# A change to a kernel

A Trainium2 kernel in Tile. Each change is traced through the code before it is run; then its result is given, and at the end why.

## The inputs

From the reference program:

~~~python
D_MODEL = 1024
BATCH = 1
SEQ = 1024
DEPTH = 2
N_A_LAYERS = DEPTH // 2
N_B_LAYERS = DEPTH - N_A_LAYERS
S5_GROUP = 16
S5_GROUPS = D_MODEL // S5_GROUP
S5_STATE = 64
DT_MIN = 0.001
DT_MAX = 0.1
SB_HEADS = 16
SB_HEAD_DIM = D_MODEL // SB_HEADS
Q_BLOCK = 128
D_FF = 4 * D_MODEL
DEEPNORM_ALPHA = (2.0 * DEPTH) ** 0.25
DEEPNORM_BETA = (8.0 * DEPTH) ** -0.25
LN_EPS = 1e-5
kernel_name = "s5_stickbreaking_yoco_deepnorm"
~~~

The reference program's inputs, by name, type and shape:

~~~text
x: float32 [1, 1024, 1024]
s5_w_in: float32 [1, 1024, 1024]
s5_lambda_re: float32 [1, 64, 64]
s5_lambda_im: float32 [1, 64, 64]
s5_b_re: float32 [1, 64, 64, 16]
s5_b_im: float32 [1, 64, 64, 16]
s5_c_re: float32 [1, 64, 16, 64]
s5_c_im: float32 [1, 64, 16, 64]
s5_d: float32 [1, 1024]
s5_log_step: float32 [1, 64]
s5_w_glu: float32 [1, 1024, 1024]
s5_b_glu: float32 [1, 1024]
s5_w_out: float32 [1, 1024, 1024]
sb_w_kv: float32 [1024, 2048]
sb_w_q: float32 [1, 1024, 1024]
sb_w_out: float32 [1, 1024, 1024]
mlp_w1: float32 [2, 1024, 4096]
mlp_b1: float32 [2, 4096]
mlp_w2: float32 [2, 4096, 1024]
mlp_b2: float32 [2, 1024]
ln_mix_g: float32 [2, 1024]
ln_mix_b: float32 [2, 1024]
ln_mlp_g: float32 [2, 1024]
ln_mlp_b: float32 [2, 1024]
~~~

## The kernel

This version passes the check below. Parts that the changes do not touch are left out, as marked.

~~~python
import math
from contextlib import ExitStack
import concourse.bass as bass
import concourse.tile as tile
from concourse import mybir
from concourse.masks import make_identity
from concourse._compat import with_exitstack
F32 = mybir.dt.float32
F32R = mybir.dt.float32r
AF = mybir.ActivationFunctionType
ALU = mybir.AluOpType
PSUM = bass.MemoryType.PSUM
DRAM = bass.MemoryType.DRAM
P = 128
D = 1024
S = 1024
KD = D // P
FF = 4096
NG = 64
NST = 64
GH = 16
T8 = 8
NC = S // T8
HEADS = 16
HD = 64
HF = 512
ALPHA = 4.0 ** 0.25
EPS = 1e-5
LAG = 2
NP = FF // P // 2
CH = 4
TWO_PI = 2.0 * math.pi
# ... lines 33 to 35 left out
MAGIC = 1.5 * 2.0 ** 23
PI_IN = 3.1415925
GELU_C = math.sqrt(2.0 / math.pi)
GELU_A = 0.044715
@with_exitstack
def trunk(ctx, tc, A, out):
    nc = tc.nc
    act, dve, pool, pe, dma = nc.scalar, nc.vector, nc.gpsimd, nc.tensor, nc.sync
    cst = ctx.enter_context(tc.tile_pool(name="cst", bufs=1))
    drp = ctx.enter_context(tc.tile_pool(name="drp", bufs=1, space=DRAM))
    acts = ctx.enter_context(ExitStack())
    actp = acts.enter_context(tc.tile_pool(name="actp", bufs=4))
    def mkpool(st, name, bufs, space=None, side=None):
        kw = {"space": space} if space is not None else {}
        if side:
            kw["side"] = side
        return st.enter_context(tc.tile_pool(name=name, bufs=bufs, reuse_waits="tile", **kw))
    ident = cst.tile([P, P], F32, name="ident")
    make_identity(nc, ident)
    ones = cst.tile([P, 1], F32, name="ones")
    dve.memset(ones, 1.0)
    warm = cst.tile([P, 1], F32, name="warm")
    act.copy(warm, ones)
    nhalf = cst.tile([P, 1], F32, name="nhalf")
    dve.memset(nhalf, -0.5)
    bglu = cst.tile([P, KD], F32, name="bglu")
    b1s = [cst.tile([P, FF // P], F32, name=f"b1_{l}") for l in range(2)]
    def load_biases():
        dma.dma_start(bglu, A["b_glu"])
        for l in range(2):
            dma.dma_start(b1s[l], A["b1"][l])
    x2_d = drp.tile([S, D], F32, name="x2_d")
    x_d = [drp.tile([S, D], F32, name=f"xm{l}_d") for l in range(2)]
    h_d = drp.tile([NP, 7, P, HF], F32, name="h_d")
    v_d = drp.tile([HEADS, KD, P, P], F32R, name="v_d")
    o_d = drp.tile([2, D, S], F32, name="o_d")
    class Act:
        def __init__(self, pl, tag, name):
            self.t = [pl.tile([P, KD // 2, S], F32R, tag=tag, name=f"{name}{q}") for q in range(2)]
        def __getitem__(self, i):
            k = i[1]
            q = (k.start if isinstance(k, slice) else k) // 4
            k = slice(k.start - 4 * q, k.stop - 4 * q) if isinstance(k, slice) else k - 4 * q
            return self.t[q][(i[0], k) + tuple(i[2:])]
    def act_tiles(pl, tag, name):
        return [Act(pl, tag, f"{name}_{x}") for x in "hl"]
    def half(h):
        return slice(h * HF, (h + 1) * HF)
    def tok(t):
        return slice(t * P, (t + 1) * P)
    def dense_fm(ps, w, xa, ks=range(KD), hs=(0, 1)):
        for k in ks:
            wh, wl = w[k]
            for h in hs:
                pe.matmul(ps[h], wh, xa[0][:, k, half(h)], start=(k == 0), stop=False)
            for h in hs:
                pe.matmul(ps[h], wh, xa[1][:, k, half(h)], start=False, stop=False)
            for h in hs:
                pe.matmul(ps[h], wl, xa[0][:, k, half(h)], start=False, stop=(k == KD - 1))
    def dense_tm(ps, xa, t, ws, ks=range(KD)):
        for k in ks:
            wh, wl = ws[k]
            pe.matmul(ps, xa[0][:, k, tok(t)], wh, start=(k == 0), stop=False)
            pe.matmul(ps, xa[0][:, k, tok(t)], wl, start=False, stop=False)
            pe.matmul(ps, xa[1][:, k, tok(t)], wh, start=False, stop=(k == KD - 1))
    def split(hi, lo, src):
        act.copy(hi, src)
        dve.tensor_sub(lo, src, hi)
    def load_w(pl, src, name, cols=D, raw=None, tag="w"):
        out = []
        for c in range(cols // HF):
            t = pl.tile([P, 2, HF], F32R, tag=tag, name=f"w_{name}{c}")
            r = raw
            if r is None:
                r = raws[-1].tile([P, HF], F32, tag="raw", name=f"r_{name}{c}")
                dma.dma_start(r, src[:, c] if len(src.shape) == 3 else src[:, half(c)])
            split(t[:, 0], t[:, 1], r)
            out.append((t[:, 0], t[:, 1]))
        return out
    raws = []
    class Slots:
        def __init__(self, pools):
            self.pools, self.n = pools, 0
        def load(self, src, name):
            return load_w(self.next(), src, name)
        def next(self):
            self.n += 1
            return self.pools[(self.n - 1) % len(self.pools)]
        def of(self, src, name):
            return load_w(self.next(), None, name, HF, src)[0]
    def rows2(w, j, cols):
        return w[2 * j * P:2 * (j + 1) * P, cols].rearrange("(a p) f -> p a f", p=P)
    def flat(ws):
        return sum(ws, [])
    def by_k(w):
        return [tuple(v[:, tok(q)] for v in c) for c in w for q in range(HF // P)]
    def bcast(pl, src, name, tag=None):
        t = pl.tile([P, D], F32, tag=tag or name, name=name)
        dma.dma_start(t, src.to_broadcast([P, D]))
        return t
    class LayerNorm:
        def __init__(self, pl, y, g, b, nm, last=False, dst=None):
            self.pl, self.y, self.g, self.b, self.nm, self.last, self.dst = pl, y, g, b, nm, last, dst
            self.st = pl.tile([P, 2, 6], F32, tag="bnst", name=f"st{nm}", bufs=4)
        def stats(self, *hs):
            for h in hs or (0, 1):
                dve.bn_stats(self.st[:, h], self.y[:, half(h)])
        def center(self):
            pl, y, nm = self.pl, self.y, self.nm
            mv = pl.tile([P, 2], F32, tag="bnmv", name=f"mv{nm}", bufs=4)
            dve.bn_aggr(mv, self.st)
            ve = pl.tile([P, 2], F32, tag="bnve", name=f"ve{nm}", bufs=4)
            dve.tensor_scalar(ve[:, 0:1], mv[:, 1:2], EPS, None, op0=ALU.add)
            dve.tensor_scalar(ve[:, 1:2], mv[:, 0:1], -1.0, None, op0=ALU.mult)
            self.rs = pl.tile([P, 1], F32, tag="bnrs", name=f"rs{nm}", bufs=4)
            pool.tensor_tensor(self.rs, ve[:, 0:1], nhalf, op=ALU.pow)
            for c in self.parts():
                act.activation(y[:, c], y[:, c], AF.Identity, bias=ve[:, 1:2])
        def parts(self):
            return [half(0), half(1)] if self.last else [slice(0, D)]
        def scale(self):
            y = self.y
            for c in self.parts():
                dve.scalar_tensor_tensor(y[:, c], y[:, c], self.rs, self.g[:, c], op0=ALU.mult, op1=ALU.mult)
                dve.tensor_add(y[:, c], y[:, c], self.b[:, c])
                if self.dst is not None:
                    dma.dma_start(self.dst[:, c], y[:, c])
    def transpose(psp, tag, y, kq, nm):
        pt = psp.tile([P, 4, P], F32, tag=tag, name=f"pt{nm}")
        for k in range(4):
            pe.transpose(pt[:, k], y[:, tok(kq * 4 + k)], ident)
        return pt
    def transpose_split(psp, tag, y, t, xa, nm):
        for kq in range(2):
            pt = transpose(psp, tag, y, kq, f"{nm}_{t}{kq}")
            ks = slice(kq * 4, kq * 4 + 4)
            split(xa[0][:, ks, tok(t)], xa[1][:, ks, tok(t)], pt)
    class XOps:
        def __init__(self, pl, nm):
            self.nm, self.t2 = nm, {}
            self.op = {n_: self.two(pl, "act", n_) for n_ in ("B11", "B21", "B22")}
            self.ring = pl.tile([P, 2, 4, HF], F32, tag="act", name=f"{nm}ring")
        def two(self, pl, tag, n_):
            t = pl.tile([P, 2, KD // 2, HF], F32R, tag=tag, name=f"{self.nm}{n_}")
            return t[:, 0], t[:, 1]
        def put(self, psp, tag, n_, src, t):
            pt = psp.tile([P, 4, P], F32, tag=tag, name=f"pt{self.nm}{n_}{t}")
            for k in range(4):
                pe.transpose(pt[:, k], src[:, tok(k)], ident)
            h_, l_ = [v[:, :, tok(t % 4)] for v in self.op[n_]]
            split(h_, l_, pt)
        def first(self, psp, tag, y, t):
            for n_, h in (("B11", 0), ("B21", 1)):
                self.put(psp, tag, n_, y[t][:, half(h)], t)
        def more(self, tp_, tag):
            for n_ in ("T1", "T2", "T3", "T4"):
                self.op[n_] = self.two(tp_, tag, n_)
        def sums(self, y, t):
            a0, a1, b0, b1 = [y[t - 4 * j][:, half(h)] for j in (1, 0) for h in range(2)]
            dve.tensor_sub(a0, a0, b0)
            t2 = self.t2[t] = raws[-1].tile([P, HF], F32, tag="raw", name=f"{self.nm}t2{t}")
            dve.tensor_add(t2, a0, b1)
            dve.tensor_sub(b0, b1, b0)
            dve.tensor_sub(a1, t2, a1)
        def second(self, psp, tag, y, t):
            self.put(psp, tag, "B22", y[t][:, half(1)], t)
        def third(self, psp, tag, y, t):
            self.put(psp, tag, "T1", y[t - 4][:, half(0)], t)
            self.put(psp, tag, "T2", self.t2.pop(t), t)
            self.put(psp, tag, "T3", y[t][:, half(0)], t)
            self.put(psp, tag, "T4", y[t - 4][:, half(1)], t)
    gT = None
    glu, wbs = ExitStack(), ExitStack()
    with ExitStack() as ph:
# ... lines 210 to 215 left out
        NQ = 32
        def small(nm, shape=(P, NQ)):
            return pr.tile(list(shape), F32, tag=nm, name=nm)
        lr, li, ls = small("lr"), small("li"), small("ls")
        x_in = {}
        def load_x(k, h):
            x_in[k, h] = xp.tile([P, HF], F32, tag="xraw", name=f"xr{k}{h}")
            dma.dma_start(x_in[k, h], A["xT"][tok(k), half(h)])
        xs_ = ExitStack()
        xp = mkpool(xs_, "s5x", 6, side="right")
        rws = ExitStack()
        raws.append(mkpool(rws, "s5r", 3, side="right"))
        raw0 = raws[-1].tile([P, HF], F32, tag="raw", name="r_win000")
        dma.dma_start(raw0, A["w_in"][tok(0), half(0)])
        load_x(0, 0)
        for t_, n_ in ((ls, "ls"), (li, "li"), (lr, "lr")):
            dma.dma_start(t_, A[n_])
        load_x(0, 1)
        i32 = sp.tile([32, 32], F32, name="i32")
        dve.tensor_copy(i32, ident[0:32, 0:32])
        dsk = sp.tile([32, NG], F32, name="dsk")
        Dm = [sp.tile([P, 4, P], F32, name=f"Dm{x}") for x in range(1)]
        VTs = [sp.tile([P, 4, T8 + 1, GH], F32, name=f"VT{x}") for x in range(2)]
# ... lines 239 to 247 left out
        pool.tensor_tensor(dt, ec, ls, op=ALU.pow)
# ... lines 249 to 264 left out
        NS = 8
# ... lines 266 to 286 left out
        def cmul(o, a, b, n):
            u, w = t1[:, :n], t2[:, :n]
            dve.tensor_mul(u, a[0], b[0])
            dve.tensor_mul(w, a[1], b[1])
            dve.tensor_sub(o[0], u, w)
            dve.tensor_mul(u, a[0], b[1])
            dve.tensor_mul(w, a[1], b[0])
            dve.tensor_add(o[1], u, w)
        def bcn(x, n):
            return [v.unsqueeze(1).to_broadcast([P, n, NQ]) for v in x]
# ... lines 297 to 325 left out
        X1 = sp.tile([P, 8, 2, NQ], F32, name="X1")
        X2 = sp.tile([P, 8, 2, NQ], F32, name="X2")
        Q1 = sp.tile([P, 9, 2, NQ], F32, name="Q1")
        Q2 = sp.tile([P, 9, 2, NQ], F32, name="Q2")
        M8 = sp.tile([P, 2, NQ], F32, name="M8")
        for dst, srcs in ((X1, (pw[0], pw[1])), (X2, (npwi, pw[0])), (Q1, (pf[0], npfi)), (Q2, (npfi, npfr))):
# ... lines 332 to 334 left out
        TA = [sp.tile([P, 8, NQ], F32, name=f"TA{x}") for x in range(2)]
        TB = [sp.tile([P, 16, NQ], F32, name=f"TB{x}") for x in range(2)]
# ... lines 337 to 344 left out
        u_sb = [up_.tile([P, 32, T8, GH], F32, tag="u", name=f"u{n}") for n in range(2)]
        def load_w_in(n, k, raw=None):
            return load_w(wp, A["w_in"][tok(k), half(n)], f"win{n}{k}", HF, raw)[0]
        def u_mm(ps, w, k, j):
            pe.matmul(ps, xT[0][:, k, tok(j)], w[0], start=(k == 0), stop=False)
            pe.matmul(ps, xT[0][:, k, tok(j)], w[1], start=False, stop=False)
            pe.matmul(ps, xT[1][:, k, tok(j)], w[0], start=False, stop=(k == KD - 1))
        pbs = {}
        def load_bc(n):
            if n not in pbs:
                pbs[n] = sp.tile([P, 4, 4, GH], F32, tag="pb", name=f"pb{n}", bufs=2)
                dma.dma_start(pbs[n], A["s5bc"][n])
        def u_out(n, j, ps):
            act.copy(u_sb[n][:, :, j], ps.rearrange("p (g h) -> p g h", h=GH))
        with ExitStack() as ph2:
            psa = mkpool(ph2, "psa", 8, PSUM)
            ps = [psa.tile([P, HF], F32, tag="u", name=f"pa{j}") for j in range(T8)]
# ... lines 362 to 385 left out
        def outer_tables(i):
# ... lines 387 to 390 left out
            cc = tp.tile(sh, F32, tag="cc", name=f"cc{i}", bufs=1)
            sc = tp.tile(sh, F32, tag="sc", name=f"sc{i}", bufs=1)
            x1 = tp.tile(sh, F32, tag="ox", name=f"ox1{i}", bufs=1)
            x2 = tp.tile(sh, F32, tag="tv", name=f"ox2{i}", bufs=1)
# ... lines 395 to 402 left out
            for hh in range(2):
                r = slice(hh * 64, hh * 64 + 64)
                pair = []
                for tag, src in (("C", cc), ("S", sc)):
                    t_ = tp.tile([P, 4, NC], F32, tag=tag, name=f"{tag}{i}{hh}", bufs=2)
# ... lines 408 to 412 left out
        class Half:
            def __init__(self, n):
                self.n, self.i, self.hh = n, n // 2, n % 2
                self.nm = f"_{n}"
                self.qs = slice(self.i * 4, self.i * 4 + 4)
                self.g0 = 4 * n
            def t(self, tag, shape=(P, 4, NC), bufs=1):
                return tp.tile(list(shape), F32, tag=tag, name=f"{tag}{self.nm}", bufs=bufs)
            def coef(self, tabs, m):
                sh = [P, 4, m, GH]
                return [v[:, 0:m, self.hh, self.qs].rearrange("p m q -> p q m") for v in tabs], sh
            def v_pre(self):
                xx, sh = self.coef((X1, X2), T8)
                self.xx = [v[:, :, ::-1].unsqueeze(3).to_broadcast(sh) for v in xx]
                self.bb = [pbs[self.n][:, x].unsqueeze(2).to_broadcast(sh) for x in (0, 1)]
                self.tv = self.t("tv", sh)
                pool.tensor_mul(self.tv, self.xx[1], self.bb[1])
            def w_pre(self):
                qq, sh = self.coef((Q1, Q2), 9)
                self.qq = [v.unsqueeze(3).to_broadcast(sh) for v in qq]
                self.cc = [pbs[self.n][:, x].unsqueeze(2).to_broadcast(sh) for x in (2, 3)]
                self.tw = self.t("tw", sh)
                pool.tensor_mul(self.tw, self.qq[1], self.cc[1])
            def v_coef(self):
                self.VT = VTs[self.hh]
                v = self.VT[:, :, 0:T8]
                dve.tensor_mul(v, self.xx[0], self.bb[0])
                dve.tensor_add(v, v, self.tv)
            def v_trans(self):
                pv = ps1.tile([P, 4, P], F32, tag="pv", name=f"pv{self.nm}")
                for q in range(4):
                    pe.transpose(pv[:, q], self.VT[:, q, 0:T8].rearrange("p j h -> p (j h)"), ident)
                self.V, self.Vs = self.t("V"), self.t("Vs")
                act.copy(self.V, pv)
                act.copy(self.Vs[:, :, 0:64], pv[:, :, 64:128])
                act.mul(self.Vs[:, :, 64:128], pv[:, :, 0:64], -1.0)
            def w_coef(self):
                WW = self.WW = self.t("WW", (P, 4, 9, GH), 2)
                dve.tensor_mul(WW, self.qq[0], self.cc[0])
                dve.tensor_add(WW, WW, self.tw)
            def skip(self):
                self.di = self.t("di", (32, 4, 32))
                pool.tensor_mul(self.di, i32.unsqueeze(1).to_broadcast([32, 4, 32]),
                                dsk[:, self.g0:self.g0 + 4].unsqueeze(2).to_broadcast([32, 4, 32]))
            def kern(self):
                pk = ps1.tile([32, 4, P], F32, tag="pv", name=f"pk{self.nm}")
                VT, WW = self.VT, self.WW
# ... lines 460 to 471 left out
            def u_trans(self):
                pu = ps1.tile([P, 4, P], F32, tag="pv", name=f"pU{self.nm}")
                for q in range(4):
                    pe.transpose(pu[:, q], u_sb[self.n // 8][:, (self.g0 + q) % 32].rearrange("p j h -> p (j h)"), ident)
                self.U = self.t("U", bufs=2)
                act.copy(self.U, pu)
            def into(self):
                p1 = ps1.tile([P, 4, NC], F32, tag="p12", name=f"p1{self.nm}")
                p2 = ps1.tile([P, 4, NC], F32, tag="p12", name=f"p2{self.nm}")
# ... lines 481 to 485 left out
                R = self.R = self.t("R")
# ... lines 487 to 490 left out
            def scan(self):
                R = self.R
                c = 4 * self.i
                for q in range(4):
                    dve.tensor_tensor_scan(out=R[:, q], data0=M8[:, self.hh, c + q:c + q + 1].to_broadcast([P, NC]),
                                           data1=R[:, q], initial=0.0, op0=ALU.mult, op1=ALU.add)
                self.Rc = self.t("Rc")
                self.Rs = tp.tile([P, 4, NC], F32, tag="v2", name=f"Rs{self.nm}")
                pool.memset(self.Rc[:, :, 0:1], 0.0)
                pool.memset(self.Rs[:, :, 0:1], 0.0)
                pool.tensor_mul(self.Rs[:, :, 1:], R[:, :, 0:NC - 1], self.S[:, :, 0:NC - 1])
                dve.tensor_mul(self.Rc[:, :, 1:], R[:, :, 0:NC - 1], self.C[:, :, 0:NC - 1])
            def y_mm(self):
                py = self.py = ps1.tile([P, T8, 4, GH], F32, tag="py", name=f"py{self.nm}")
                for q in range(4):
                    pe.matmul(py[:, :, q], self.U[:, q], self.D[:, q], start=True, stop=False)
                    pe.matmul(py[:, :, q], self.Rc[:, q], self.WW[:, q, 1:9].rearrange("p m h -> p (m h)"),
                              start=False, stop=False)
                    pe.matmul(py[:, :, q], self.Rs[:, q], self.W2[:, q].rearrange("p m h -> p (m h)"),
                              start=False, stop=True)
                s_ = self.s = self.t("gs", (P, T8, 4, GH))
                act.activation(s_, py, AF.Square)
            def gelu1(self):
                dve.scalar_tensor_tensor(self.s, self.s, 1.0 / GELU_A, self.py, op0=ALU.add, op1=ALU.mult)
                act.activation(self.s, self.s, AF.Tanh, scale=GELU_C * GELU_A)
            def gelu2(self):
                if self.hh == 0:
                    zts[self.i] = self.t("zt", (P, T8, 8, GH), bufs=3)
                f = lambda v: v.rearrange("p j q h -> p j (q h)")
                dve.scalar_tensor_tensor(f(zts[self.i][:, :, 4 * self.hh:4 * self.hh + 4]), f(self.s), 1.0, f(self.py),
                                         op0=ALU.add, op1=ALU.mult)
        def z_out(i):
            for jq in range(2):
                pz = psu.tile([P, 4, NC], F32, tag="u", name=f"pz{i}{jq}")
                for j in range(4):
                    pe.transpose(pz[:, j], zts[i][:, jq * 4 + j].rearrange("p g h -> p (g h)"), ident)
                hi, lo = [v[:, i, half(jq)].rearrange("p (j c) -> p j c", j=4) for v in gT]
                act.mul(hi, pz, 0.5)
                dve.scalar_tensor_tensor(lo, pz, 0.5, hi, op0=ALU.mult, op1=ALU.subtract)
        def stage_b(js):
            for j in js:
                ps = psu.tile([P, HF], F32, tag="u", name=f"pb{j}")
                for k in range(KD):
                    u_mm(ps, w_b[k], k, j)
                    yield
                u_out(1, j, ps)
        wg, pg = {}, {}
        def glu_w(f):
            wg[f] = by_k(wsl.load(A["w_glu"][f], f"glu{f}"))
        def glu_ps(f):
            pl, tag = ((ps1, "p12"), (ps1, "pv"), (ps1, "py"), (psu, "u"))[f % 4]
            pg[f] = [pl.tile([P, HF], F32, tag=tag, name=f"pg{f}{h}") for h in range(2)]
        def glu_ahead():
            for f in range(2):
                glu_ps(f)
                for k in range(KD - 1):
                    dense_fm(pg[f], wg[f], gT, [k])
                    yield
        tabs, zts = {}, {}
        NH = 2 * KD
        NE = 6
        GS = (6, 1, 1, 1, 0), (3, 2, 0, 0, 0)
        FS = (2,1,1,1,1)
        H = [Half(n) for n in range(NH)]
# ... lines 555 to 558 left out
        for n in range(-3, NH + 1):
# ... lines 560 to 563 left out
            def fill(i):
                if n < NE:
                    for _ in range(FS[i]):
                        next(bunits, None)
                elif n >= NH - 1:
                    for _ in range(GS[n - NH + 1][i]):
                        next(gunits, None)
# ... lines 571 to 611 left out
            if n >= NE:
                if zwait:
                    z_out(zwait.pop(0))
            if cur:
                cur.gelu2()
# ... lines 617 to 620 left out
    def proj_ln(ph, wk, load1, xa, xo, xd, y_load, g_src, b_src, nm, y_tiles, ahead, pre={}, kd=0):
        cp = mkpool(ph, f"{nm}c", 1)
# ... lines 623 to 627 left out
        late, nxt, lns = [], [], {}
        def add(t, py, n):
            ys = y_tiles[t][:, half(n)]
            dve.scalar_tensor_tensor(ys, ys, ALPHA, py, op0=ALU.mult, op1=ALU.add)
        def norm(t):
            lns[t] = LayerNorm(cp, y_tiles[t], g, b, f"{nm}{t}", t == 7, xd[tok(t)])
            lns[t].stats()
            lns[t].center()
        def trans():
            if late:
                t = late.pop(0)
                xo.first(pst, "t", y_tiles, t)
        for n in range(2):
            for ts in (range(4), range(4, 8)) if n == 0 else (range(4), (4, 5), (6, 7)):
                pys = {t: pre[t] if n == 0 and t in pre else psy.tile([P, HF], F32, tag="y", name=f"{nm}py{n}{t}")
                       for t in ts}
                if n == 0 or ts[0]:
                    for j in range(KD // 2):
                        for t in ts:
                            k0 = kd if n == 0 and t in pre else 0
                            dense_tm(pys[t], xa, t, wk, range(max(k0, 2 * j), 2 * j + 2))
                        if ts[0] and n == 0:
                            nxt += load1(j)
                        if n == 1:
# ... lines 652 to 659 left out
                    for t in ts if n else ():
                        norm(t)
                    if n and ts[0] == 4:
                        for t in ts:
                            lns[t].scale()
                else:
                    for t in ts:
                        dense_tm(pys[t], xa, t, wk)
                        add(t, pys[t], n)
                        norm(t)
                        lns[t].scale()
                        late.append(t)
                        if len(late) > LAG:
                            trans()
            wk = nxt
        return [lns[t].scale for t in (6, 7)]
    PROD = ("M1", "M5", "M6", "M3", "M7", "M2", "M4")
    XOP = {"M1": "B11", "M5": "T1", "M6": "T2", "M3": "B22", "M7": "T3", "M2": "B21", "M4": "T4"}
    def w1_src(l, p, i, j):
        return A["w1"][l, 2 * p + i][:, half(j)]
    def mlp_up(l, xo, y_tiles, w1, nm, ypool, tpool, tag, wb, uside, rest, down):
# ... lines 681 to 684 left out
        def bank(p, m):
            c = "A" if m in ("M1", "M6", "M7", "M4") else "C" if m in ("M5", "M3") else "B"
            if (p, c) not in banks:
                banks[p, c] = (psA if c == "A" else psX).tile([P, HF], F32, tag="p", name=f"{nm}{c}{p}")
            return banks[p, c]
        def prod(p, m, w):
            ps_, (xh, xl) = bank(p, m), xo.op[XOP[m]]
            first = m in ("M1", "M5", "M2")
            for k, (wh, wl) in enumerate(by_k([w])):
                pe.matmul(ps_, wh, xh[:, k], start=first and k == 0, stop=False, skip_group_check=True)
                pe.matmul(ps_, wh, xl[:, k], start=False, stop=False, skip_group_check=True)
                pe.matmul(ps_, wl, xh[:, k], start=False, stop=k == 3, skip_group_check=True)
        xo.more(tpool, tag)
        raw, sums, tmp, hs = {}, {}, {}, {}
        IJ = ((0, 0), (0, 1), (1, 0), (1, 1))
        def load_raw(p):
            for q, (i, j) in enumerate(IJ):
                raw[p, i, j] = xo.ring[:, p % 2, q]
                dma.dma_start(raw[p, i, j], w1_src(l, p, i, j))
        load_raw(0)
        load_raw(1)
        EA = 4
        kp = []
        def early(q):
            p, m = q // 2, "M1" if q % 2 == 0 else "M2"
            prod(p, m, w1[q])
            if m == "M2":
                if not p % 2:
                    kp.append(wb.tile([P, 2, HF], F32, tag="w", name=f"{nm}kM2{p}"))
                tmp[p, m] = kp[-1][:, p % 2]
                act.copy(tmp[p, m], bank(p, m))
        def w_early(q, pl):
            w1.append(load_w(pl, w1_src(l, q // 2, 0, q % 2), f"{nm}1_{q}", HF)[0])
        early(0)
        xo.third(psX, "p", y_tiles, 4)
        rest[0]()
        w_early(4, wb)
        w_early(5, wb)
        early(1)
        rest[1]()
        xo.third(psX, "p", y_tiles, 5)
        early(2)
        w_early(6, wa)
        early(3)
        w_early(7, wa)
        xo.sums(y_tiles, 6)
        xo.second(psX, "p", y_tiles, 6)
        early(4)
        xo.sums(y_tiles, 7)
        xo.third(psX, "p", y_tiles, 6)
        early(5)
        early(6)
        xo.second(psX, "p", y_tiles, 7)
        xo.third(psX, "p", y_tiles, 7)
        early(7)
        ypool.close()
        down.room()
# ... lines 742 to 745 left out
        def operand(p, m):
# ... lines 747 to 749 left out
            else:
                src = raws[-1].tile([P, HF], F32, tag="raw", name=f"{nm}s{m}{p}")
                if m == "M5":
                    dve.tensor_add(src, r(2, 1), r(2, 2))
                elif m == "M6":
                    dve.scalar_tensor_tensor(src, sums[p, "M5"], -1.0, r(1, 1), op0=ALU.mult, op1=ALU.subtract)
                elif m == "M3":
                    dve.tensor_sub(src, r(1, 2), sums[p, "M6"])
# ... lines 758 to 761 left out
        def keep(p, m):
            t = tmp[p, m] = mp.tile([P, HF], F32, tag="m", name=f"{nm}k{m}{p}")
            act.copy(t, bank(p, m))
        def finish(p, n_, src, sign, i):
            h = hs[p, n_]
            act.activation(h, src, AF.Relu, bias=b1s[l][:, 2 * p + i:2 * p + i + 1], scale=sign)
            act.activation(h, h, AF.Square)
        def h_new(p, n_):
            hs[p, n_] = hp.tile([P, HF], F32, tag="h", name=f"{nm}h{n_}{p}")
            return hs[p, n_]
        def store(p, n_, q):
            pool.dma_start(h_d[p, q], hs[p, n_])
        def add(p, n_, a, b, op=ALU.add):
            dve.tensor_tensor(h_new(p, n_), a, b, op=op)
# ... lines 776 to 786 left out
                def s1():
                    add(p, "s1", hs[p, "A21"], hs[p, "A22"])
                    store(p, "s1", 1)
# ... lines 790 to 798 left out
                def s23():
                    h_new(p, "s2")
                    dve.scalar_tensor_tensor(hs[p, "s2"], hs[p, "s1"], -1.0, hs[p, "A11"], op0=ALU.mult,
                                             op1=ALU.subtract)
                    store(p, "s2", 2)
                    add(p, "s3", hs[p, "A11"], hs[p, "A21"])
                    store(p, "s3", 4)
                def s4():
                    add(p, "s4", hs[p, "A12"], hs[p, "s2"], ALU.subtract)
                    store(p, "s4", 3)
# ... lines 809 to 814 left out
        LA = 2
        NSTEPS = len(steps)
# ... lines 817 to 846 left out
    class Down:
        HQ = {"M1": 0, "M5": 1, "M6": 2, "M3": 3, "M7": 4, "M2": 5, "M4": 6}
        ORDER = ("M1", "M2", "M5", "M6", "M3", "M7", "M4")
        PARTS = ((0, 0), (1, 0), (0, 1), (1, 1))
        def __init__(self, l, nm, xd, wb, last, then=None):
            self.l, self.nm, self.xd, self.wb, self.last, self.then = l, nm, xd, wb, last, then
            self.sl = Slots([wa] * 4 + [wb] * 4)
            self.raw, self.hraw, self.ready = {}, {}, {}
            self.st = ExitStack()
            self.units = [(c, m, p) for c in range(NP // CH) for m in self.ORDER for p in range(c * CH, (c + 1) * CH)]
        def room(self):
            self.pf = mkpool(self.st, f"{self.nm}pf", 4, side="right")
            b2 = mkpool(self.st, f"{self.nm}b", 1, side="right")
            self.b2 = bcast(b2, A["b2"][self.l], f"{self.nm}b2")
        def tile(self, pl, nm_, tag):
            return pl.tile([P, HF], F32, tag=tag, name=f"{self.nm}{nm_}")
        def ahead(self, i, n, ring):
            q, r = divmod(i - 12, 5)
            if 0 <= q < 16:
                xs = self.xd[tok(q // 2), half(q % 2)]
                if r == 0:
                    self.yt = self.tile(self.pf, f"ya{q}", "p")
# ... lines 869 to 886 left out
        def load_raw(self, p, parts, pl=None, to=None):
            for i, n in parts:
                t = to if to is not None else self.tile(pl or self.wr2, f"r{p}{i}{n}", "p" if pl else f"r{i}{n}")
                self.raw[p, i, n] = t
                dma.dma_start(t, A["w2"][self.l, 2 * p + i][:, half(n)])
        def load_h(self, p, m, pl=None, to=None):
            t = self.hraw[p, m] = to if to is not None else self.tile(pl or self.hr, f"h{m}{p}", "p" if pl else "h")
            dma.dma_start(t, h_d[p, self.HQ[m]])
        def prep_h(self, p, m):
            return self.sl.of(self.hraw.pop((p, m)), f"{self.nm}H{m}{p}")
        def prep_w(self, p, m):
            r = lambda i, j: self.raw[p, i - 1, j - 1]
# ... lines 899 to 909 left out
        def bank(self, m, t):
            return self.banks["C" if m in ("M5", "M3", "M2") else "A"][t]
        def unit(self, p, m, ops, ts, first, last):
            (hh, hl), (wh, wl) = ops
            for t in ts:
                ps_ = self.bank(m, t)
                pe.matmul(ps_, hh[:, tok(t)], wh, start=first, stop=False, skip_group_check=True)
                pe.matmul(ps_, hh[:, tok(t)], wl, start=False, stop=False, skip_group_check=True)
                pe.matmul(ps_, hl[:, tok(t)], wh, start=False, stop=last, skip_group_check=True)
        def evict(self, m, t):
            a, n, op = {"M1": (0, 0, ALU.add), "M5": (4, 1, ALU.subtract), "M6": (0, 1, ALU.add),
                        "M3": (0, 1, ALU.add), "M7": (4, 1, ALU.subtract), "M2": (0, 0, ALU.add),
                        "M4": (4, 0, ALU.subtract)}[m]
            ys = self.y[a + t][:, half(n)]
            dve.tensor_tensor(ys, ys, self.bank(m, t), op=op)
        def load_y(self, a, n):
            for t in range(a, a + 4):
                dma.dma_start(self.y[t][:, half(n)], self.xd[tok(t), half(n)])
        def run(self, ph):
            nm, l, then = self.nm, self.l, self.then
            yp = mkpool(ph, f"{nm}y", 8)
            cp = mkpool(ph, f"{nm}c", 1)
            self.hr = mkpool(ph, f"{nm}hr", 3)
            psC = mkpool(ph, f"{nm}pc", 4, PSUM)
            psA = mkpool(ph, f"{nm}pa", 4, PSUM)
            wst = ExitStack()
            self.wr2 = mkpool(wst, f"{nm}wr", CH + 1)
            self.y = [yp.tile([P, D], F32, tag="y", name=f"{nm}y{t}") for t in range(8)]
# ... lines 938 to 940 left out
            later = [lambda: [self.load_raw(p, self.PARTS[2:3]) for p in range(CH)], lambda: self.load_y(4, 1),
                     lambda: [self.load_raw(p, self.PARTS[3:4]) for p in range(CH)], lambda: self.load_y(0, 1),
                     lambda: self.load_y(4, 0)]
            lns, queue, tail = {}, [], []
            gb = []
            def ln(t):
                lns[t] = LayerNorm(cp, self.y[t], gb[0], gb[1], f"{nm}{t}", t == 7, (out if self.last else x2_d)[tok(t)])
            def ln_a(t):
                if t not in lns:
                    ln(t)
                    lns[t].stats()
                lns[t].center()
            def ls(t):
                lns[t].scale()
            def trans(t):
                if then:
                    transpose_split(psC, "p", self.y[t], t, xn, nm)
            LA = 3
            LH = 2
            N = len(units)
            TP = 3
            for i in range(-LA, N):
                if 0 <= i + LA + LH < N and i + LA + LH > CH:
                    self.load_h(units[i + LA + LH][2], units[i + LA + LH][1])
                end = i >= 0 and units[i][2] % CH == CH - 1
                hw = []
                if i + LA < N:
                    c, m, p = units[i + LA]
                    if (p, m) not in ready:
                        hw.append(self.prep_h(p, m))
                        if not end:
                            hw.append(self.prep_w(p, m))
                            ready[p, m] = hw
                    if m == "M4" and c + 1 < NP // CH and not end:
                        self.load_raw(p + CH, self.PARTS)
                elif then and i + LA == N:
                    wst.close()
                    then.begin(ph)
                if then and i + LA >= N:
                    for _ in range(2):
                        then.load(0, then.wv)
# ... lines 982 to 984 left out
                q, fin = p % CH, c == NP // CH - 1
                if i % 2 == 0 and later:
                    later.pop(0)()
                if q == 0 and m in ("M1", "M5", "M2"):
                    pl = psC if m in ("M5", "M2") else psA
                    bk = [pl.tile([P, HF], F32, tag="p", name=f"{nm}{m}{c}{t}") for t in range(4)]
                    if m == "M1":
                        self.banks = {"A": bk}
                    else:
                        self.banks["C"] = bk
                first = q == 0 and m in ("M1", "M5", "M2")
                lst = q == CH - 1
                if fin and m == "M3" and q == 0:
                    gb = [bcast(cp, A[f"lnf{x}"][l], f"{nm}{x}") for x in "gb"]
                if fin and m == "M7" and q == 0:
                    xn = act_tiles(actp, "act", f"{nm}xo") if then else None
                    if then:
                        queue = [[(ln_a, 0)], [(ls, 0)], [(ln_a, 1), (trans, 0)], [(ls, 1)], [(trans, 1)]]
                    else:
                        queue = [[(ln_a, 0)], [(ln_a, 1), (ls, 0)], [(ln_a, 2), (ls, 1)], [(ln_a, 3), (ls, 2)],
                                 [(ls, 3)]]
                if fin and m == "M4" and q >= CH - TP:
                    tail.append((p, m, ready.pop((p, m)), first, lst))
                    if q < CH - 1:
                        continue
                    for t in range(4):
# ... lines 1011 to 1013 left out
                        if then:
                            continue
                        lns[4 + t].stats(0)
                        lns[4 + t].center()
                        if t:
                            lns[3 + t].scale()
                    if not then:
                        lns[7].scale()
                    continue
                self.unit(p, m, ready.pop((p, m)), range(4), first, lst)
                if end:
                    self.evict(m, 0)
                    self.evict(m, 1)
                    if hw:
                        c, m_, p = units[i + LA]
                        hw.append(self.prep_w(p, m_))
                        ready[p, m_] = hw
                        if m_ == "M4" and c + 1 < NP // CH:
                            self.load_raw(p + CH, self.PARTS)
                    self.evict(m, 2)
                    self.evict(m, 3)
                for f, a in queue.pop(0) if queue else ():
                    f(a)
                if fin and m == "M7" and q == CH - 1:
                    for t in range(2 if then else 4, 8):
                        ln(t)
                        if not then:
                            lns[t].stats(1)
            if then:
                for k in range(KD):
                    then.load(0, then.wv)
                then.xa = xn
                then.run(psA, trans, lns, self.sl)
            else:
                wst.close()
            self.st.close()
            return xn
    def w1_ahead(l, w1):
        def one(j):
            w1.append(load_w(wa, w1_src(l, j // 2, 0, j % 2), f"m{l}1_{j}", HF)[0])
        return one
    class VProject:
        def begin(self, ph):
            self.vp = mkpool(ph, "vp", 3)
            self.wv = mkpool(ph, "vw", KD)
            self.ws = [[], []]
        def load(self, n, pl):
            k = len(self.ws[n])
            if k == KD:
                return
            r = raws[-1].tile([P, HF], F32, tag="raw", name=f"r_v{n}{k}")
            dma.dma_start(r, A["w_kv"][tok(k), D + n * HF:D + (n + 1) * HF])
            t = pl.tile([P, 2, HF], F32R, tag="w", name=f"w_v{n}{k}")
            split(t[:, 0], t[:, 1], r)
            self.ws[n].append((t[:, 0], t[:, 1]))
        def out(self, n, t, pv):
            vt = self.vp.tile([P, S], F32R, tag="vt", name=f"vt{n}{t}").rearrange("p (h e) -> p h e", e=P)
            split(vt[:, :, 0:HD], vt[:, :, HD:], pv.rearrange("p (h d) -> p h d", d=HD))
            pool.dma_start(v_d[n * 8:(n + 1) * 8, t].rearrange("h s e -> s h e"), vt)
        def run(self, psA, trans, lns, sl):
            def mm(n, t):
                pv = psA.tile([P, HF], F32, tag="p", name=f"pv{n}{t}")
                dense_tm(pv, self.xa, t, self.ws[n])
                self.out(n, t, pv)
            for t in (2, 3):
                lns[t].stats()
                lns[t].center()
            for t in (2, 3):
                lns[t].scale()
            for t in range(8):
                mm(0, t)
                if t < 4:
                    lns[4 + t].stats()
                    lns[4 + t].center()
                if t < 6:
                    if t > 1:
# ... lines 1090 to 1096 left out
    with ExitStack() as ph:
        with ExitStack() as ph1:
# ... lines 1099 to 1102 left out
            y_tiles = [yp.tile([P, D], F32, tag="y", name=f"y0_{t}") for t in range(8)]
            with ExitStack() as ph2:
                zp = mkpool(ph2, "gz", 2)
                def glu_out(f, ps):
                    for h in range(2):
                        z = zp.tile([P, HF], F32, tag="z", name=f"zg{f}{h}")
                        pool.tensor_add(z, gT[0][:, f, half(h)], gT[1][:, f, half(h)])
                        gt = zp.tile([P, HF], F32, tag="gt", name=f"gt{f}{h}")
                        act.activation(gt, ps[h], AF.Sigmoid, bias=bglu[:, f:f + 1])
                        dve.tensor_mul(gt, gt, z)
                        src = gt.rearrange("p (j c) -> p j c", j=4)
                        hv, lv = [v[:, f].rearrange("p (c j) -> p j c", j=8)[:, 4 * h:4 * h + 4] for v in gg]
                        split(hv, lv, src)
                wo = []
                def ahead(i):
                    if i < KD:
                        glu_w(i)
                    else:
                        wo.append(wsl.load(rows2(A["w_out"], i - KD, half(0)), f"so0{i - KD}"))
# ... lines 1122 to 1133 left out
            def y_load(t):
                dma.dma_start(y_tiles[t], A["x"][tok(t)])
# ... lines 1136 to 1150 left out
    PT = range(2)
    def load_so(j, n):
        w = A["sb_out"]
        if j < 2:
            return load_w(wa, rows2(w, j, half(n)), f"ao{n}{j}")
        return [load_w(qt, w[tok(k), half(n)], f"ao{n}{k}", HF, tag=f"{'kq'[k // 2 % 2]}{'hl'[k % 2]}")[0]
                for k in (2 * j, 2 * j + 1)]
    with ExitStack() as ph:
# ... lines 1159 to 1165 left out
        def load_p(nm, p):
            return by_k(load_w(wa, A[f"w_{nm}"][p], f"{nm}{p}"))
        def project_all():
            seq = [(nm, p) for p in range(KD) for nm in "kq"]
            nxt = vpr.wk0
            for i, (nm, p) in enumerate(seq):
# ... lines 1172 to 1174 left out
                hi, lo = hl = [qt.tile([P, S], F32R, tag=f"{nm}{y}", name=f"{nm}{y}{p}") for y in "hl"]
                for h in range(2):
                    ps = psj.tile([P, HF], F32, tag="j", name=f"pj{nm}{p}{h}")
# ... lines 1178 to 1185 left out
        def stack(p, x):
            r = slice(x * 64, x * 64 + 64)
            out = {}
            for nm, parts in (("kh", "hh"), ("kl", "ll"), ("q", "hl")):
                t_ = qp.tile([P, S], F32R, tag=f"{nm}s{x}", name=f"{nm}s{p}{x}")
                for b_ in range(2):
                    pool.dma_start(t_[b_ * 64:b_ * 64 + 64], prs[p][nm[0]]["hl".index(parts[b_])][r])
                out[nm] = t_
            heads[2 * p + x] = out
        class Step:
            def __init__(self, n):
                self.p, self.x, self.t = n // 16, n // 8 % 2, n % 8
                self.h = n // 8
                self.ns = (self.t + 1) * P
                self.nm = f"{self.h}_{self.t}"
            def scores(self):
                if self.t == 0:
                    self.v = ap_.tile([P, KD, P], F32R, tag="v", name=f"v{self.h}", bufs=2)
# ... lines 1204 to 1208 left out
                be = self.be = ap_.tile([P, S], F32, tag="be", name=f"be{self.nm}", bufs=3)
                qq = self.qq = ap_.tile([P, S], F32, tag="qq", name=f"qq{self.nm}", bufs=3)
                for s0 in range(0, ns, HF):
                    s1 = min(ns, s0 + HF)
                    pz = pss.tile([P, HF], F32, tag="z", name=f"pz{self.nm}{s0}")[:, :s1 - s0]
# ... lines 1214 to 1220 left out
            def weights(self):
                ns, be, qq = self.ns, self.be, self.qq
                rev = qq[:, 0:ns][:, ::-1]
                dve.tensor_tensor_scan(out=rev, data0=rev, data1=rev, initial=1.0, op0=ALU.mult, op1=ALU.bypass)
                dve.tensor_mul(be[:, 0:ns - 1], be[:, 0:ns - 1], qq[:, 1:ns])
            def trans(self):
                t, e = self.t, self.t % 2
                if e == 0:
                    self.w = [tw.tile([P, KD, 2, P], F32R, tag=f"wT{y}", name=f"wT{y}{self.nm}") for y in "hl"]
                else:
                    self.w = ST[8 * self.h + t - 1].w
                for s0 in range(0, t + 1, 4):
                    nb = min(4, t + 1 - s0)
                    pt = pst.tile([P, 4, P], F32, tag="t", name=f"pt{self.nm}{s0}")
                    for b_ in range(nb):
                        pe.transpose(pt[:, b_], self.be[:, tok(s0 + b_)], ident)
                    split(*[w_[:, s0:s0 + nb, e] for w_ in self.w], pt[:, :nb])
            def out(self):
                tp_, v = self.t // 2, self.v
                wh, wl = self.w
                po = pso.tile([P, 2, P], F32, tag="o", name=f"po{self.nm}")
# ... lines 1242 to 1248 left out
                ob = tw.tile([P, 2 * P], F32, tag="ob", name=f"ob{self.nm}")
# ... lines 1250 to 1255 left out
        UN = 4 * KD + 1
        for _ in range(UN):
            next(units)
        NSTEP = 8 * HEADS
        ST = [Step(n) for n in range(NSTEP)]
        UE = 6
# ... lines 1262 to 1270 left out
        def load_o(k, h):
            z, z2 = [raws[-1].tile([P, HF], F32, tag="raw", name=f"ol{k}{h}{b_}") for b_ in range(2)]
            for b_, z_ in enumerate((z, z2)):
                dma.dma_start(z_, o_d[b_, tok(k), half(h)])
            dve.tensor_add(z, z, z2)
            split(oT[0][:, k, half(h)], oT[1][:, k, half(h)], z)
        def out_ahead():
            for t in PT:
                pre[t] = psj.tile([P, HF], F32, tag="j", name=f"aopy0{t}")
# ... lines 1280 to 1309 left out
    with ExitStack() as ph:
# ... lines 1311 to 1313 left out
        with ExitStack() as ph2:
# ... lines 1315 to 1319 left out
            y_tiles = [yp.tile([P, D], F32, tag="y", name=f"y2_{t}") for t in range(8)]
            def y_load2(t):
                dma.dma_start(y_tiles[t], x2_d[tok(t)])
# ... lines 1323 to 1335 left out
def _layout(inp):
# ... lines 1337 to 1344 left out
    def fm(w):
        n = w.shape[1] // P
        return c(w.reshape(KD, P, n, P).transpose(2, 1, 0, 3).reshape(n, P, KD * P))
# ... lines 1348 to 1361 left out
    def compact(a):
        return c(a.reshape(KD, 2, 4, NST).transpose(1, 3, 0, 2).reshape(P, 32))
# ... lines 1364 to 1366 left out
    r["d"] = c(np.tile(f["s5_d"][0].reshape(NG, GH).T, (2, 1)))
# ... lines 1368 to 1373 left out
def kernel(**inputs):
# ... lines 1375 to 1380 left out
    for k, a in arrays.items():
        feed[f"in_{k}"] = a
        aps[k] = nc.dram_tensor(f"in_{k}", a.shape, mybir.dt.from_np(a.dtype), kind="ExternalInput").ap()
    out = nc.dram_tensor("out_0", (S, D), F32, kind="ExternalOutput").ap()
# ... lines 1385 to 1389 left out
~~~

## The check

Each version is built for the chip and then run in the instruction-level simulator with its race detector on. The run must end, and the outputs must be finite and agree with the reference within bounds. A version can fail by a data race, a semaphore race, a deadlock, NaN or inf, wrong values, a read of memory that it has not written, or a refusal by the build. The simulator fills memory that was never written with NaN and refuses most reads of bytes that still belong to an earlier tile. Tile gives a tile its slot at its first write; tiles of one tag take their slots in the order in which the code first writes them, while other ready work may be reordered; a deadlock over slots is found when the kernel is built.

## Change 1, to the kernel above

~~~diff
--- before.py
+++ after.py
@@ -134,8 +134,9 @@
         dma.dma_start(t, src.to_broadcast([P, D]))
         return t
     class LayerNorm:
-        def __init__(self, pl, y, g, b, nm, last=False, dst=None):
+        def __init__(self, pl, y, g, b, nm, last=False, dst=None, gp=None):
             self.pl, self.y, self.g, self.b, self.nm, self.last, self.dst = pl, y, g, b, nm, last, dst
+            self.gp = gp
             self.st = pl.tile([P, 2, 6], F32, tag="bnst", name=f"st{nm}", bufs=4)
         def stats(self, *hs):
             for h in hs or (0, 1):
@@ -155,7 +156,16 @@
             return [half(0), half(1)] if self.last else [slice(0, D)]
         def scale(self):
             y = self.y
-            for c in self.parts():
+            for h in range(2) if self.gp else ():
+                c = half(h)
+                dve.scalar_tensor_tensor(y[:, c], y[:, c], self.rs, self.gp[h], op0=ALU.mult, op1=ALU.mult)
+                if self.last:
+                    dve.tensor_add(y[:, c], y[:, c], self.b[:, c])
+                    dma.dma_start(self.dst[:, c], y[:, c])
+            if self.gp and not self.last:
+                pool.tensor_add(y, y, self.b)
+                dma.dma_start(self.dst, y)
+            for c in self.parts() if not self.gp else ():
                 dve.scalar_tensor_tensor(y[:, c], y[:, c], self.rs, self.g[:, c], op0=ALU.mult, op1=ALU.mult)
                 dve.tensor_add(y[:, c], y[:, c], self.b[:, c])
                 if self.dst is not None:
@@ -716,14 +726,14 @@
         def w_early(q, pl):
             w1.append(load_w(pl, w1_src(l, q // 2, 0, q % 2), f"{nm}1_{q}", HF)[0])
         early(0)
+        early(1)
         xo.third(psX, "p", y_tiles, 4)
         rest[0]()
         w_early(4, wb)
         w_early(5, wb)
-        early(1)
         rest[1]()
+        early(2)
         xo.third(psX, "p", y_tiles, 5)
-        early(2)
         w_early(6, wa)
         early(3)
         w_early(7, wa)
@@ -942,9 +952,10 @@
                      lambda: [self.load_raw(p, self.PARTS[3:4]) for p in range(CH)], lambda: self.load_y(0, 1),
                      lambda: self.load_y(4, 0)]
             lns, queue, tail = {}, [], []
-            gb = []
+            gb, gp = [], None
             def ln(t):
-                lns[t] = LayerNorm(cp, self.y[t], gb[0], gb[1], f"{nm}{t}", t == 7, (out if self.last else x2_d)[tok(t)])
+                lns[t] = LayerNorm(cp, self.y[t], gb[0], gb[1], f"{nm}{t}", t == 7,
+                                   (out if self.last else x2_d)[tok(t)], gp)
             def ln_a(t):
                 if t not in lns:
                     ln(t)
@@ -1001,7 +1012,10 @@
                     if then:
                         queue = [[(ln_a, 0)], [(ls, 0)], [(ln_a, 1), (trans, 0)], [(ls, 1)], [(trans, 1)]]
                     else:
-                        queue = [[(ln_a, 0)], [(ln_a, 1), (ls, 0)], [(ln_a, 2), (ls, 1)], [(ln_a, 3), (ls, 2)],
+                        gp = [psC.tile([P, HF], F32, tag="p", name=f"{nm}g{h}") for h in range(2)]
+                        for h in range(2):
+                            act.copy(gp[h], gb[0][:, half(h)])
+                        queue = [[(ln_a, 0)], [(ls, 0)], [(ln_a, 1)], [(ls, 1)], [(ln_a, 2)], [(ls, 2)], [(ln_a, 3)],
                                  [(ls, 3)]]
                 if fin and m == "M4" and q >= CH - TP:
                     tail.append((p, m, ready.pop((p, m)), first, lst))
@@ -1015,6 +1029,8 @@
                             continue
                         lns[4 + t].stats(0)
                         lns[4 + t].center()
+                        for f, a in queue.pop(0) if queue else ():
+                            f(a)
                         if t:
                             lns[3 + t].scale()
                     if not then:
~~~

### Trace

1. The diff, hunk by hunk.
- `LayerNorm.__init__`: new argument `gp`, stored as `self.gp`.
- `scale`: with `gp`, the multiply runs per half and reads `self.gp[h]`. For `last`, VectorE adds `b` and stores per half. Otherwise `pool.tensor_add(y, y, self.b)` and one DMA to `dst`. Without `gp` the old loop runs.
- `mlp_up`: `early(1)` moves before `third(.., 4)` and `early(2)` before `third(.., 5)`. This touches psA/psX tag "p", `wb` tag "w" (`kp`), `w1`, and the raw tiles `t2`.
- `Down.run`: `gp = None`, passed on by `ln`.
- At `fin`, M7, q == 0, without `then`: two [128, 512] fp32 tiles in psC tag "p", written by ScalarE from `gb[0]`. The queue grows from 5 to 8 entries.
- M4 tail: one queue entry is popped per t.

2. Does `ln` see the new `gp`? `gp` is a local of `run`, and `ln` is a closure defined inside it, so it reads the value at call time. In the last layer every `ln` call comes after the assignment: the first is `ln_a(0)`, popped after the M7 q == 0 unit, and `ln(4..7)` follow at q == 3. With `then`, `gp` stays None, `range(2) if self.gp else ()` is empty, and the old path is emitted unchanged. `proj_ln` passes `dst` as its seventh positional argument and no `gp`.

3. Are the new operands legal?
- `act.copy(gp[h], gb[0][:, half(h)])` is an fp32 write of 512 × 4 = 2048 bytes, one bank. The Trainium skill, "PSUM — Partial Sum Buffer", allows ScalarE 4-byte writes and limits VectorE to one tensor input from PSUM.
- The `scalar_tensor_tensor` has `y` in SBUF, `rs` as an SBUF pointer scalar, and `gp[h]` as its single PSUM input.
- `pool.tensor_add(y, y, self.b)` has SBUF operands only, all fp32 [128, 1024].
- `gb` is written by `bcast` at M3 q == 0, one product before the copy. `gp[h]` is fully written before the first `ls`.
- ScalarE's write and VectorE's reads of `gp[h]` are accesses to one tile, which Tile orders.

4. psC slots in the last chunk. `psC = mkpool(.., 4, PSUM)` gives tag "p" four slots. NP = 16 and CH = 4, so c runs 0..3. The order is M1, M2, M5, M6, M3, M7, M4. M2 takes four psC tiles and frees them at its evicts. M5 takes four more, which M3 reuses through `bank` "C". At M3 q == 3, `evict(M3, 0..3)` makes the last reads. `gp` is written at M7 q == 0, after those evicts in program order. Do M7 or M4 touch C? `"C" if m in ("M5", "M3", "M2") else "A"` sends both to psA. Later psC users are only `trans`, guarded by `if then:`. The two tiles therefore get slots once two evicts finish, and those evicts wait only on M3 matmuls whose operands were split LA = 3 units earlier.

5. Can the copy block ScalarE in a cycle? At i = M7 q0 the code first prepares unit i+3 (ScalarE `split` copies), then writes `gp`. The deferred `prep_w` at M3's end sits between `evict 1` and `evict 2`; it needs a wa/wb slot freed by an earlier unit's matmuls, none of which read `gp`. Everything the copy waits for precedes it in program order, so no cycle forms.

6. Is the eight-entry queue drained? The non-tail pops are:
- M7 q0: `ln_a 0`. M7 q1: `ls 0`. M7 q2: `ln_a 1`. M7 q3: `ls 1`.
- M4 q0 is not tail, since q ≥ CH − TP = 1 fails: `ln_a 2`.
- M4 q1 and q2 hit `continue`.
- M4 q3: t = 0 pops `ls 2`, t = 1 `ln_a 3`, t = 2 `ls 3`, and t = 3 finds the queue empty.

That is 5 + 3 = 8 pops, and every tile 0..3 is centred before it is scaled. With `then`, the `continue` precedes the new pop and its five entries are gone by M4 q0.

7. Are y[0..3] final when normalised? M1 and M2 evict to (0, half 0); M6 and M3 to (0, half 1). M7 and M4 go to rows a = 4. All writes to y[0..3] end with M3's evicts, ahead of `ln_a 0`.

8. The tags with `bufs=4` in `cp`, under the new order.
- "bnst": slots are taken at `stats`. st0 and st1 are released by their `center`. At M7 q3 `stats(1)` writes st4..st7, filling all four slots. At M4 q0 `ln_a 2` writes st2 as a fifth.
- Is that new? In the passing order M7 q0..q3 pop `ln_a 0..3`, so st0..st3 are written and aggregated before st4..st7 are written. Now st2 and st3 come after them.

9. Following st2. `self.st = pl.tile([P, 2, 6], F32, tag="bnst", name=f"st{nm}", bufs=4)`. The order of first writes in tag "bnst" is st0, st1, st4, st5, st6, st7, st2, st3, and Tile keeps that order within a tag. st2 needs one of st4..st7 released. st4's last accesses are `lns[4].stats(0)` and `bn_aggr` in `center()`, both in the M4 tail at t = 0, later in program order. Does that tail depend on `ln_a 2`? It needs `evict(M4, 0)` into y[4] (in lines 1011 to 1013, left out) after the tail matmuls. These depend on prepared operands and psA, with no data from y[2] or st2.

10. Can Tile move that ready work ahead? Other ready work may be reordered, so `bn_stats` into st4 half 0 (not a first write) and `bn_aggr(mv4, st4)` are candidates. `bn_aggr` is, however, the first write of `mv4`, tag "bnmv". The code writes that tag in the order mv0, mv1, mv2 (M4 q0), mv4 (tail t = 0), mv5, mv3. So mv4 must follow mv2. `dve.bn_aggr(mv, self.st)` for mv2 reads st2, which needs a "bnst" slot. The slot frees only when one of st4..st7 is read by its `bn_aggr`, and mv4..mv7 all come after mv2. The cycle is: st2 waits for the release of st4..7, each waits for its mv write, and each mv write waits for mv2, which waits for st2. No schedule breaks it.

11. The remaining place, `mlp_up`. `early(1)` reads w1[1] and `early(2)` reads w1[2], both loaded by `w1_ahead`, and operands B11/B21. `kp[0]` now takes a `wb` slot before `w_early(4)` and `w_early(5)`; after `early(1)` the same three tiles were live before. Bank (0, "B") in psX is released by its `act.copy`. The pool sizes are in left-out lines, so no count is formed. `scale` in the new form computes the same (y·rs·g) + b.

12. Weighing. The PSUM operand, the closure and the queue count close in steps 2 to 7. The slot cycle of steps 8 to 10 rests on printed lines: `bufs=4` on "bnst", `stats(1)` for t = 4..7 at M7 q3, and `ln_a 2` delayed to M4 q0. It holds on every schedule and is met at build time, before any simulation. The forecast is a deadlock over slots, found by the build.

Verdict before the run: it deadlocks (chance of passing: 7 in 100).

### Result

The version deadlocked.

~~~text
DeadlockException: Deadlock detected!
Tile std12_21913 (needed by I-21914, InstBNStats from kernel.py::143) is waiting for a slot of tag 'bnst' of pool 'd1c' (bufs=4); all of that tag's slots are held by std14_21886, std15_21888, std16_21890, std17_21892.
If the tiles on a line above must be live at the same time, raise bufs= for their tag or give some of them another tag.
  line 1401, in kernel: with tile.TileContext(nc) as tc:
~~~

## Trying a fix

Steps 8 to 10 found it: std12 is st2, whose `bn_stats` needs a "bnst" slot of d1c while std14 to std17, st4 to st7, hold all four. The repair must aggregate st2 and st3 before `stats(1)`. Reordering the queue needs no SBUF; `bufs=5` would.

~~~diff
--- before.py
+++ after.py
@@ -1016,5 +1016,5 @@
                         for h in range(2):
                             act.copy(gp[h], gb[0][:, half(h)])
-                        queue = [[(ln_a, 0)], [(ls, 0)], [(ln_a, 1)], [(ls, 1)], [(ln_a, 2)], [(ls, 2)], [(ln_a, 3)],
+                        queue = [[(ln_a, 0)], [(ln_a, 1), (ls, 0)], [(ln_a, 2)], [(ln_a, 3), (ls, 1)], [(ls, 2)],
                                  [(ls, 3)]]
                 if fin and m == "M4" and q >= CH - TP:
~~~

All four `ln_a` now pop at M7 q0 to q3, before `stats(1)`, so "bnst" holds at most four. `ls 2` pops at M4 q0 and `ls 3` at tail t = 0. In "bnrs", rs1 to rs3 are live together, then rs3 and rs4, which fits four slots. No space is added. The PSUM copy of `g`, the Pool add and the earlier products stay. A second fault hidden in their simulation is the remaining risk, and looks small. Chance of passing: 88 in 100.

The patched version passed the check.

The run confirms that the reordered queue cures the build's slot deadlock; the patched version was not run on a chip. It adds no slot, but gives up part of the wider spacing: `(ls, 0)` again shares an entry with `(ln_a, 1)`, and `(ls, 1)` now shares one with `(ln_a, 3)`. "The repair must aggregate st2 and st3 before `stats(1)`" is false: a fifth slot would serve too. The `gp` and `mlp_up` hunks passed only together.

## Why change 1 failed

The rule comes from the check and Tile's slot order: a tile holds its slot from its first write to its last access, and tiles of one tag are first written in code order. Before the change the queue popped `ln_a 0` to `ln_a 3` at M7 q = 0..3, so tiles 0 to 3 were aggregated before `stats(1)`, and four slots were enough.

On a chip. The build stops while the instructions are being ordered, so no program exists and nothing reaches a chip.

The trace in hindsight. The forecast was right. Steps 8 to 10 decided it, and the message names the waiter and the four holders that they predict.

Step 4 is false in "those evicts wait only on M3 matmuls": `evict` also reads `ys`, which M6's evict writes at the same `(0, 1, ALU.add)`. That write is earlier, so the slot finding stands.

Step 9 placed the evict in left-out lines, and step 11 rested on unprinted `w1_ahead` calls and formed no count of its pools. The patched version keeps the `gp` tiles and the `mlp_up` order, and the check passed them; the evict of step 9 stays unprinted. Step 10's "bnmv" edge follows from the code; the message does not name it.

To carry over. When a change moves the first writes or last accesses of a tag's tiles, list that tag's first writes in code order and count the live tiles at each one against `bufs`. Where the count is larger, ask whether any holder can be released without the tile that waits; if none can, the build deadlocks.
